# A change to a kernel

A Trainium2 kernel in Tile for eight cores. Each change is traced through the code before it is run; then its result is given, and at the end why.

## The inputs

From the reference program:

~~~python
D_MODEL = 1024
BATCH = 1
SEQ = 256
DEPTH = 2
CHUNK = 64
WINDOW = 128
WIN_CHUNKS = WINDOW // CHUNK
WIN_KEYS = WIN_CHUNKS * CHUNK
ATTN_WIDTH = D_MODEL // 2
POOL_WIDTH = D_MODEL - ATTN_WIDTH
HEAD_DIM = 64
N_Q_HEADS = ATTN_WIDTH // HEAD_DIM
N_KV_HEADS = 2
Q_PER_KV = N_Q_HEADS // N_KV_HEADS
KV_WIDTH = N_KV_HEADS * HEAD_DIM
POOL_WINDOWS = (2, 4, 8, 16)
N_POOL_GROUPS = len(POOL_WINDOWS)
POOL_GROUP_WIDTH = POOL_WIDTH // N_POOL_GROUPS
IN_WIDTH = ATTN_WIDTH + 2 * KV_WIDTH + POOL_WIDTH
D_FF = 2816
N_EXPERTS = 8
TOP_K = 2
N_DENSE = (DEPTH + 1) // 2
N_MOE = DEPTH // 2
RMS_EPS = 1e-6
kernel_name = "hybrid_swa_sink_pool_moe_sandwich"
_drawn_inputs = setup_float32
def setup_float32(seed: int = 0) -> dict:
    key = jax.random.key(0)
    ks = jax.random.split(key, 20)
    f = jnp.float32
    def nrm(k, shape, fan_in):
        return jax.random.normal(k, shape, f) * (fan_in ** -0.5)
    def gain(k, shape):
        return 1.0 + 0.1 * jax.random.normal(k, shape, f)
    return {
        "x": jax.random.normal(ks[0], (BATCH, SEQ, D_MODEL), f),
        "pre_mix_gain": gain(ks[1], (DEPTH, D_MODEL)),
        "w_in": nrm(ks[2], (DEPTH, D_MODEL, IN_WIDTH), D_MODEL),
        "attn_sinks": jax.random.normal(ks[3], (DEPTH, N_Q_HEADS), f),
        "pool_w": nrm(ks[4], (DEPTH, N_POOL_GROUPS, POOL_GROUP_WIDTH, POOL_GROUP_WIDTH), POOL_GROUP_WIDTH),
        "pool_scale": gain(ks[5], (DEPTH, POOL_WIDTH)),
        "attn_out_gain": gain(ks[6], (DEPTH, ATTN_WIDTH)),
        "pool_out_gain": gain(ks[7], (DEPTH, POOL_WIDTH)),
        "w_out": nrm(ks[8], (DEPTH, D_MODEL, D_MODEL), D_MODEL),
        "post_mix_gain": gain(ks[9], (DEPTH, D_MODEL)),
        "pre_ffn_gain": gain(ks[10], (DEPTH, D_MODEL)),
        "post_ffn_gain": gain(ks[11], (DEPTH, D_MODEL)),
        "dense_w_gate": nrm(ks[12], (N_DENSE, D_MODEL, D_FF), D_MODEL),
        "dense_w_up": nrm(ks[13], (N_DENSE, D_MODEL, D_FF), D_MODEL),
        "dense_w_down": nrm(ks[14], (N_DENSE, D_FF, D_MODEL), D_FF),
        "moe_router": nrm(ks[15], (N_MOE, D_MODEL, N_EXPERTS), D_MODEL),
        "moe_w_gate": nrm(ks[16], (N_MOE, N_EXPERTS, D_MODEL, D_FF), D_MODEL),
        "moe_w_up": nrm(ks[17], (N_MOE, N_EXPERTS, D_MODEL, D_FF), D_MODEL),
        "moe_w_down": nrm(ks[18], (N_MOE, N_EXPERTS, D_FF, D_MODEL), D_FF),
    }
def setup_float32(seed=0):
    import zlib
    import numpy as np
    out = dict(_drawn_inputs(seed))
    spreads = {}
    factors = {}
    for name, (base, spread) in spreads.items():
        noise = np.random.default_rng([zlib.crc32(name.encode()), seed]).standard_normal(out[name].shape)
        drawn = base * np.exp(spread * noise) if base else spread * noise
        out[name] = __import__('jax').numpy.asarray(drawn.astype(out[name].dtype))
    for name, factor in factors.items():
        out[name] = (out[name] * factor).astype(out[name].dtype)
    return out
def setup_inputs():
    return {k: jnp.asarray(v).astype(jnp.bfloat16) for k, v in setup_float32(0).items()}
~~~

## The kernel

This version passes the check below. Parts that the changes do not touch are left out, as marked.

~~~python
import ml_dtypes
import numpy as np
from concourse import bass, mybir
BF = mybir.dt.bfloat16
F16 = mybir.dt.float16
F32 = mybir.dt.float32
ACT = mybir.ActivationFunctionType
ALU = mybir.AluOpType
AX = mybir.AxisListType
C8 = ("core_a", "core_b", "hbm")
G8 = [list(range(8))]
EPS = 1e-6
CAP = 128
CAP_LOW = 96
FF = 2816
ASC = 2.0**-6
def input_shard_spec():
    return {
        "pool_w": (None, ("core_a", "core_b"), None, "hbm"),
        "pool_scale": (None, C8),
        "attn_sinks": (None, C8),
        "dense_w_gate": (None, None, C8),
        "dense_w_up": (None, None, C8),
        "dense_w_down": (None, C8, None),
        "moe_w_gate": (None, C8, None, None),
        "moe_w_up": (None, C8, None, None),
        "moe_w_down": (None, C8, None, None),
    }
def _tables():
    p = np.arange(128)
    bias = np.full((8, 128, 512), -1e30, np.float32)
    for h in range(8):
        slope = 2.0 ** -(h + 1)
        for a, off in ((0, 0), (1, 256)):
            nk = 128 if a == 0 else 256
            t = a * 128 + p[:, None]
            s = np.arange(nk)[None, :]
            n = t // 64
            ok = (s // 64 == n) | (s // 64 == n - 1)
            bias[h, :, off : off + nk] = np.where(ok, -slope * np.abs(t - s), -1e30)
    pt = np.zeros((8, 128, 384), np.float32)
    for c in range(8):
        w = (2, 4, 8, 16)[c // 2]
        t = np.arange(256)
        cnt = np.minimum(t + 1, w)
        m = ((t[None, :] - t[:, None] >= 0) & (t[None, :] - t[:, None] < w)) / cnt[None, :]
        m = m - np.eye(256)
        pt[c, :, 0:256] = m[0:128, :]
        pt[c, :, 256:384] = m[128:256, 128:256]
    c16 = np.zeros((128, 128 + 64 + 128), np.float32)
    c16[:, 0:128] = np.eye(128)
    for a in range(2):
        for i in range(16):
            c16[p % 16 == i, 128 + a * 32 + a * 16 + i] = 1.0 / ASC
    c16[:, 192:] = np.arange(128)[None, :] - 512
    cb = np.zeros((128, 258), np.float32)
    cb[:, 0:2] = (p[:, None] // 64) == np.arange(2)[None, :]
    cb[:, 2:130] = (p[:, None] < p[None, :]) - 512.0 * np.eye(128)
    cb[:, 130:] = ((p[:, None] % 32) == (p[None, :] % 32)) / 1024.0
    return (
        bias.astype(ml_dtypes.bfloat16),
        pt.astype(np.float16),
        c16.astype(np.float16),
        cb.astype(ml_dtypes.bfloat16),
        (np.arange(4)[:, None] == p[None, :] // 32).astype(ml_dtypes.bfloat16),
    )
def kernel(tc, ins, outs):
    nc = tc.nc
    out = outs[0]
    tb_bias, tb_pt, tb_16, tb_b, tb_j = [nc.inline_tensor(t, name=f"tab{i}") for i, t in enumerate(_tables())]
    pid = nc.sync.partition_id()
    with tc.sbuf_pool(name="sb", bufs=1) as sb, tc.psum_pool(name="ps", bufs=1) as ps, tc.manual_schedule():
        def bank(k, name, dt=F32, cols=512):
            return ps.tile([128, cols], dt, name=name, tag=f"b{k}")
        nc.scalar.preload_act_table_set("natural_log_exp_and_others")
        zt = sb.tile([128, 512], BF, name="zt")
        nc.vector.memset(zt[:], 0.0)
        ones = sb.tile([128, 128], BF, name="ones")
        nc.gpsimd.memset(ones[:], 1.0)
        epst = sb.tile([128, 1], F32, name="epst")
        nc.vector.memset(epst[:], EPS)
        eps4 = sb.tile([128, 4], F32, name="eps4")
        nc.vector.memset(eps4[:, 0:3], 0.0)
        nc.vector.memset(eps4[:, 3:4], EPS)
        def after(dma, ins):
            tc.add_manual_dep(
                dma.ins, ins.ins.name, mybir.DependencyInfo(mybir.DependencyClass.Sync, mybir.DependencyReason.DATA), reason="pacing"
            )
        x0 = sb.tile([128, 2, 1024], BF, name="x0", tag="big", bufs=2)
        xsrc = ins["x"][0].rearrange("(a p) d -> p a d", p=128)
        nc.sync.dma_start(out=x0[:, 0], in_=xsrc[:, 0])
        nc.scalar.dma_start(out=x0[:, 1], in_=xsrc[:, 1])
        c16 = sb.tile([128, 320], F16, name="c16")
        nc.scalar.dma_start(out=c16[:], in_=tb_16[:, :])
        ident = c16[:, 0:128]
        iota = c16[:, 192:320]
        gr = sb.tile([24, 128], BF, name="gr")
        gpy = sb.tile([128, 24], F32, name="gpy")
        nc.scalar.dma_start(out=gr[0:8], in_=ins["pre_mix_gain"][0].rearrange("(k p) -> k p", p=128))
        nc.gpsimd.dma_start(out=gr[8:24, 0:64], in_=ins["attn_out_gain"].rearrange("l (r p) -> (l r) p", p=64))
        nc.gpsimd.dma_start(out=gr[8:24, 64:128], in_=ins["pool_out_gain"].rearrange("l (r p) -> (l r) p", p=64))
        def load_win(l):
            w = sb.tile([128, 8, 320], BF, name=f"win{l}", tag="win", bufs=2)
            src = ins["w_in"][l].rearrange("(k p) f -> p k f", p=128)
            nc.sync.dma_start(out=w[:, :, 0:64], in_=src[:, :, bass.ds(pid * 64, 64)])
            win.append(w)
            def rest():
                d = nc.sync.dma_start(out=w[:, :, 64:128], in_=src[:, :, bass.ds((pid // 4) * 64 + 512, 64)])
                nc.sync.dma_start(out=w[:, :, 128:192], in_=src[:, :, bass.ds((pid // 4) * 64 + 640, 64)])
                nc.sync.dma_start(out=w[:, :, 192:320], in_=src[:, :, bass.ds((pid // 2) * 128 + 768, 128)])
                return d
            return rest
        def load_wout(l):
            w = sb.tile([128, 8, 1024], BF, name=f"wout{l}", tag="wout")
            wout.append(w)
            src = ins["w_out"][l].rearrange("(b r p) f -> b p r f", b=2, p=64)
            def part(q0, q1):
                return [
                    nc.sync.dma_start(out=w[b * 64 : (b + 1) * 64, q * 2 : q * 2 + 2], in_=src[b, :, q * 2 : q * 2 + 2])
                    for q in range(8)
                    for b in range(2)
                    if q0 <= q * 2 + b < q1
                ][0]
            return part
        win, wout, wout_rest, win_rest = [], [], [], []
        load_win(0)()
        bias = sb.tile([128, 2, 256], BF, name="bias")
        nc.sync.dma_start(out=bias[:].rearrange("p a k -> p (a k)"), in_=tb_bias[bass.ds(pid, 1)].rearrange("o p f -> p (o f)"))
        pt = sb.tile([128, 384], F16, name="pt")
        nc.sync.dma_start(out=pt[:], in_=tb_pt[bass.ds(pid, 1)].rearrange("o p f -> p (o f)"))
        xo_b = sb.tile([128, 256], BF, name="xo_b")
        nc.sync.dma_start(out=xo_b[:], in_=ins["x"][0, bass.ds(pid * 32, 32)].rearrange("t (j c) -> j t c", j=4))
        c32 = sb.tile([128, 128], F32, name="c32")
        cb = sb.tile([128, 258], BF, name="cb")
        poolw = sb.tile([128, 2, 64], BF, name="poolw")
        psc = sb.tile([128, 2], F32, name="psc")
        snk = sb.tile([128, 2], F32, name="snk")
        wr = sb.tile([128, 8, 8], BF, name="wr")
        wr8 = sb.tile([8, 1024], BF, name="wr8", tag="act2")
        gL = {}
        with nc.allow_non_contiguous_dma(reason="small"):
            nc.gpsimd.dma_start(out=snk[:], in_=ins["attn_sinks"].rearrange("l o -> o l").broadcast_to([128, 2]))
            nc.gpsimd.dma_start(out=psc[64:128], in_=ins["pool_scale"].rearrange("l p -> p l"))
            nc.sync.dma_start(out=poolw[:], in_=ins["pool_w"].rearrange("l o p f -> p l (o f)"))
            nc.sync.dma_start(out=cb[:], in_=tb_b[:, :])
        indj = sb.tile([4, 128], BF, name="indj")
        nc.gpsimd.dma_start(out=indj[:], in_=tb_j[:, :])
        g4t = sb.tile([4, 4, 2, 256], BF, name="g4t", tag="mact")
        g4 = {}
        for i, key in enumerate(("post_mix_gain", "pre_ffn_gain", "post_ffn_gain", "pre_mix_gain")):
            g4[key] = g4t[:, i]
            nc.gpsimd.dma_start(out=g4[key], in_=ins[key].rearrange("l (j c) -> j l c", j=4))
        nc.gpsimd.tensor_copy(c32[:], cb[:, 130:258])
        def spread_gains(copy, k, *keys):
            pg = bank(k, f"pgain{keys[0][0]}{keys[0][1]}")
            g = sb.tile([128, len(keys), 256], BF, name=f"g_{keys[0][0]}{keys[0][1]}")
            for i, (key, l) in enumerate(keys):
                nc.tensor.matmul(pg[:, i * 256 : (i + 1) * 256], lhsT=indj[:], rhs=g4[key][:, l, :], start=True, stop=True)
                gL[key, l] = g[:, i, :]
            copy(g[:].rearrange("p i c -> p (i c)"), pg[:, 0 : len(keys) * 256])
        nc.gpsimd.dma_start(out=wr8[:], in_=ins["moe_router"][0].rearrange("(k p) e -> k (p e)", p=128))
        def spread_router(k):
            pw = bank(k, "pwr")
            for e in range(8):
                nc.tensor.matmul(
                    pw[:, e * 8 : (e + 1) * 8],
                    lhsT=wr8[:].rearrange("k (p e) -> k e p", e=8)[:, e],
                    rhs=ident[0:8, 0:8],
                    start=True,
                    stop=True,
                )
            nc.vector.tensor_copy(wr[:], pw[:, 0:64].rearrange("p (e k) -> p k e", e=8))
        wout0_part = load_wout(0)
        wout0_part(0, 7)
        dg = sb.tile([128, 8, 352], BF, name="dg", tag="dgu", bufs=2)
        du = sb.tile([128, 8, 352], BF, name="du", tag="dgu", bufs=2)
        dd = sb.tile([128, 3, 1024], BF, name="dd", tag="dd")
        def load_dense(ins_after):
            after(wout0_part(7, 8), ins_after)
            nc.sync.dma_start(out=dg[:], in_=ins["dense_w_gate"][0].rearrange("(k p) f -> p k f", p=128))
            nc.sync.dma_start(out=du[:], in_=ins["dense_w_up"][0].rearrange("(k p) f -> p k f", p=128))
            nc.sync.dma_start(out=dd[:, 0:2], in_=ins["dense_w_down"][0, 0:256].rearrange("(k p) f -> p k f", p=128))
            nc.sync.dma_start(out=dd[0:96, 2], in_=ins["dense_w_down"][0, 256:352])
            win_rest.append(load_win(1))
        CH = [(0, 6), (6, 12), (12, 18), (18, 22)]
        wg = sb.tile([128, 8, FF], BF, name="wg")
        wu = sb.tile([128, 8, FF], BF, name="wu")
        WD = [(0, 3, "wdp", 1), (3, 2, "dgu", 2), (5, 2, "dgu", 2), (7, 3, "dd", 1), (10, 2, "win", 2), (12, 2, "win", 2), (14, 8, "wout", 1)]
        wd, wtiles = {}, {}
        def moe_pieces():
            sg = ins["moe_w_gate"][0, 0].rearrange("(k p) f -> p k f", p=128)
            su = ins["moe_w_up"][0, 0].rearrange("(k p) f -> p k f", p=128)
            sd = ins["moe_w_down"][0, 0].rearrange("(k p) f -> p k f", p=128)
            for b, e in CH:
                f = slice(b * 128, e * 128)
                for w, src in ((wg, sg), (wu, su)):
                    for k in range(8):
                        yield nc.sync.dma_start(out=w[:, k, f], in_=src[:, k, f])
            for b, n, tag, nb in WD:
                w = sb.tile([128, n, 1024], BF, name=f"wd{b}", tag=tag, bufs=nb)
                wtiles[b] = w
                for i in range(n):
                    wd[b + i] = w[:, i]
            for c0, cn in RANGES:
                f = slice(c0, c0 + cn)
                for b, n, *_ in WD:
                    for i in range(0, n, 4):
                        e = min(n, i + 4)
                        yield nc.sync.dma_start(out=wtiles[b][:, i:e, f], in_=sd[:, b + i : b + e, f])
        pieces = moe_pieces()
        def prefetch(n, ins_after):
            for i in range(n):
                d = next(pieces, None)
                if d is not None and i == 0 and ins_after is not None:
                    after(d, ins_after)
        n_id = [0]
        def yg_of(l):
            return gpy[:, 8 + 8 * l : 16 + 8 * l]
        def t(shape, dt, tag):
            n_id[0] += 1
            return sb.tile(shape, dt, name=f"{tag}_{n_id[0]}", tag=tag)
        def bcast(dst, src, tag, **kw):
            with tc.collective(replica_groups=G8, shared_outs=[dst], sems=1) as cc:
                (r,) = cc.sems
                inc = cc.remote_dma_broadcast_einops(dst, src, remote_sem=r, **kw)
                cc.wait_inc(r, inc, acquire=[dst])
        def inv_sqrt(src, scale, shape, tag):
            ln = t(shape, F32, tag + "_ln")
            nc.scalar.activation(ln[:], src, ACT.Ln, scale=scale, bias=epst[:])
            r = t(shape, F32, tag)
            nc.scalar.activation(r[:], ln[:], ACT.Exp, scale=-0.5)
            return r
        def keep_warm(n, k):
            pw = bank(k, f"pw{n_id[0]}_{k}")
            n_id[0] += 1
            for _ in range(n):
                nc.tensor.matmul(pw[:], lhsT=zt[:, 0:128], rhs=zt[:], start=True, stop=True)
        def pad(n, k):
            pw = bank(k, f"pad{n_id[0]}_{k}")
            n_id[0] += 1
            for _ in range(n):
                nc.tensor.matmul(pw[:, 0:64], lhsT=zt[:, 0:128], rhs=zt[:, 0:64], start=True, stop=True)
        def sum_sq(x, st, c):
            sq = t([128, 256], BF, "junk")
            nc.scalar.activation(sq[:], x, ACT.Square, accum_out=st[:, c : c + 1])
        def new_stats():
            return t([128, 4], F32, "stats")
        def post_and_pre(x_old, st, f, f_act, key, l, key2, l2, spread):
# ... lines 249 to 254 left out
            if spread:
                vg = sb.tile([128, 256], F32, name=f"vg{l}{key}", tag="mth", bufs=2)
                nc.vector.tensor_tensor(vg[:], v[:], gL[key2, l2], op=ALU.mult)
                xog = sb.tile([128, 256], F32, name=f"xog{l}{key}", tag="mth", bufs=2)
# ... lines 259 to 273 left out
            if spread:
                nc.vector.scalar_tensor_tensor(h[:], vg[:], r[:, 0:1], xog[:], op0=ALU.mult, op1=ALU.add)
                d2 = sb.tile([128, 128], F16, name=f"d2{l}{key}", tag="ye", bufs=3)
                nc.vector.tensor_scalar(d2[:], ident, r2[:, 0:1], None, op0=ALU.mult)
                return xn, (h, d2, lambda: nc.vector.scalar_tensor_tensor(xn[:], v[:], r[:, 0:1], x_old, op0=ALU.mult, op1=ALU.add))
            nc.vector.scalar_tensor_tensor(xn[:], v[:], r[:, 0:1], x_old, op0=ALU.mult, op1=ALU.add)
            nc.vector.scalar_tensor_tensor(h[:], xn[:], r2[:, 0:1], gL[key2, l2], op0=ALU.mult, op1=ALU.mult)
            return xn, h
        def send_T(h, tag, on_sent):
            hT = t([128, 2, 128], F16, f"hTo{tag}")
            h, d2, then = h if tag != "e" else (h, ident, lambda: None)
            pT = [bank(6 + c2, f"pT{tag}{c2}") for c2 in range(2)]
            for c2 in range(2):
                nc.tensor.matmul(pT[c2][:, 0:128], lhsT=h[:, c2 * 128 : (c2 + 1) * 128], rhs=d2[:] if tag != "e" else ident, start=True, stop=True)
            nc.vector.tensor_copy(hT[:, 0], pT[0][:, 0:128])
            then()
            on_sent(nc.scalar.copy(hT[:, 1], pT[1][:, 0:128]))
            if tag == "e":
                keep_warm(1, 3)
                return hT
            keep_warm(5 if tag == "f0" else 7, 3)
            hA = [sb.tile([128, 8, 128], F16, name=f"hA{tag}{c2}", tag="bigh", bufs=6) for c2 in range(2)]
            with tc.collective(replica_groups=G8, shared_outs=[hA[0][:], hA[1][:]], sems=2) as cc:
                incs = [
                    cc.remote_dma_broadcast_einops(hA[c2][:], hT[:, c2], remote_sem=cc.sems[c2], repeat="R p f -> S p R f")
                    for c2 in range(2)
                ]
                for c2 in range(2):
                    cc.wait_inc(cc.sems[c2], incs[c2], acquire=[hA[c2][:]])
            return hA
        KS = (0, 2, 4, 6, 1, 3, 5, 7)
        def mix(l, rhs, proj_vu, x_old, st, key2, l2):
            w = win[l]
            s2 = [bank((4, 6)[a], f"s{l}{a}") for a in range(2)]
            nc.vector.tensor_copy(bias[:, 0, 128:129], snk[:, l : l + 1])
            nc.vector.tensor_copy(bias[:, 1, 0:1], snk[:, l : l + 1])
            def add_bias():
                for a in range(2):
                    nk = 129 if a == 0 else 256
                    nc.tensor.matmul(s2[a][:, 0:nk], lhsT=ident, rhs=bias[:, a, 0:nk], start=True, stop=False)
            if l:
                add_bias()
            pq = bank(0, f"pq{l}")
            pk = bank(1, f"pk{l}")
            for k in KS:
                nc.tensor.matmul(pq[0:64, 0:256], lhsT=w[:, k, 0:64], rhs=rhs(k), start=(k == KS[0]), stop=(k == KS[-1]))
                nc.tensor.matmul(
                    pk[64:128, 0:256], lhsT=w[:, k, 64:128], rhs=rhs(k), start=(k == KS[0]), stop=(k == KS[-1]), tile_position=(0, 64)
                )
            if l == 0:
                add_bias()
            pvu = [bank(2 + a, f"pvu{l}{a}") for a in range(2)]
            proj_vu(pvu[0], w, 0, 0, 3)
            qT = t([64, 256], F16, "qT")
            kT = t([64, 256], F16, "kT")
            nc.scalar.activation(qT[:], pq[0:64, 0:256], ACT.Copy, scale=0.125)
            nc.vector.tensor_copy(kT[:], pk[64:128, 0:256])
            nc.tensor.matmul(s2[0][:, 0:128], lhsT=qT[:, 0:128], rhs=kT[:, 0:128], start=False, stop=True)
            nc.tensor.matmul(s2[1][:, 64:256], lhsT=qT[:, 128:256], rhs=kT[:, 64:256], start=False, stop=True)
            proj_vu(pvu[0], w, 0, 3, 8)
            proj_vu(pvu[1], w, 1, 0, 8)
            vu = t([128, 2, 192], F16, "vu")
            nm = t([128, 2], F32, "nm")
            for a in range(2):
                nk = 129 if a == 0 else 256
                nc.vector.reduce_max(nm[:, a : a + 1], s2[a][:, 0:nk], axis=AX.X, negate=True)
            e = t([128, 2, 256], F16, "e")
            den = t([128, 2], F32, "den")
            ri = t([128, 2], F32, "ri")
            pr = t([128, 2, 256], F16, "pr")
            for a in range(2):
                nk = 129 if a == 0 else 256
                nc.scalar.activation(e[:, a, 0:nk], s2[a][:, 0:nk], ACT.Exp, bias=nm[:, a : a + 1], accum_out=den[:, a : a + 1])
            nc.vector.tensor_copy(vu[:, 0], pvu[0][:, 0:192])
            nc.scalar.copy(vu[:, 1], pvu[1][:, 0:192])
            for a in range(2):
                nc.vector.reciprocal(ri[:, a : a + 1], den[:, a : a + 1])
                nk = 128 * (a + 1)
                nc.vector.tensor_scalar(pr[:, a, 0:nk], e[:, a, 0:nk], ri[:, a : a + 1], None, op0=ALU.mult)
            ppool = bank(5, f"ppool{l}")
            nc.tensor.matmul(ppool[:, 0:256], lhsT=vu[:, 0, 64:192], rhs=pt[:, 0:256], start=True, stop=False)
            nc.tensor.matmul(ppool[:, 128:256], lhsT=vu[:, 1, 64:192], rhs=pt[:, 256:384], start=False, stop=True)
            ppT = [bank(4, f"ppT{l}0", F16, 384), bank(7, f"ppT{l}1", F16, 384)]
            pT = t([128, 384], F16, "pT")
            nc.tensor.transpose(ppT[0][:, 0:128], pr[:, 0, 0:128], ident)
            for b in range(2):
                nc.tensor.transpose(ppT[1][:, b * 128 : (b + 1) * 128], pr[:, 1, b * 128 : (b + 1) * 128], ident)
            pooled = t([128, 256], F16, "pooled")
            nc.scalar.copy(pooled[:], ppool[:, 0:256])
            nc.vector.tensor_copy(pT[:, 0:128], ppT[0][:, 0:128])
            nc.vector.tensor_copy(pT[:, 128:384], ppT[1][:, 0:256])
            y = t([128, 8, 32], F16, "y")
            yv = y[:].rearrange("p s t -> p (s t)")
            pyp = bank(5, f"pyp{l}")
            nc.tensor.matmul(pyp[64:128, 0:256], lhsT=poolw[:, l, :], rhs=pooled[:], start=True, stop=True)
            sent = nc.scalar.activation(yv[64:128], pyp[64:128, 0:256], ACT.Copy, scale=psc[64:128, l : l + 1])
            if l == 0:
                sum_sq(x_old, st, 3)
            pya = bank(0, f"pya{l}")
            nc.tensor.matmul(pya[0:64, 0:128], lhsT=vu[:, 0, 0:64], rhs=pT[:, 0:128], start=True, stop=True)
            nc.tensor.matmul(pya[0:64, 128:256], lhsT=vu[64:128, 0, 0:64], rhs=pT[64:128, 128:256], start=True, stop=False)
            nc.tensor.matmul(pya[0:64, 128:256], lhsT=vu[:, 1, 0:64], rhs=pT[:, 256:384], start=False, stop=True)
            nc.vector.tensor_copy(yv[0:64], pya[0:64, 0:256])
            if l == 0:
                load_dense(sent)
                spread_gains(nc.vector.tensor_copy, 4, ("post_mix_gain", 0), ("pre_ffn_gain", 0))
                spread_gains(nc.scalar.copy, 6, ("post_ffn_gain", 0), ("pre_mix_gain", 1))
            else:
                prefetch(12, sent)
            keep_warm(7, 3)
            yr = t([128, 8, 32], F16, "yr")
            bcast(yr[:], y[:], f"y{l}", rearrange="R p S f -> S p R f")
            sq = t([128, 8, 32], BF, "ysq")
            nc.scalar.activation(sq[:], yr[:], ACT.Square)
            ygd = t([128, 8, 32], F16, "ygd")
            nc.vector.tensor_tensor(ygd[:], yr[:], yg_of(l).unsqueeze(2).broadcast_to([128, 8, 32]), op=ALU.mult)
            pss = bank(7, f"pyss{l}")
            for r in range(8):
# ... lines 392 to 419 left out
        RANGES = ((0, 512), (512, 256), (768, 256))
        def exchange_sum(emit, tag, pfs):
            rv = [sb.tile([128, 2, n], F16, name=f"rv{tag}{q}", tag="bigh", bufs=6) for q, (_, n) in enumerate(RANGES)]
            with tc.collective(replica_groups=G8, shared_outs=[r[:] for r in rv], sems=3) as cc:
                incs = []
                for q in range(3):
                    part = emit(q)
                    incs.append(
                        cc.remote_dma_broadcast_einops(
                            rv[q][:], part[:], remote_sem=cc.sems[q], rearrange="R (S i) a f -> S (R i) a f"
                        )
                    )
                for q in range(3):
                    cc.wait_inc(cc.sems[q], incs[q], acquire=[rv[q][:]])
            for q, (c0, n) in enumerate(RANGES):
                for a in range(2):
                    for j in range(n // 256):
                        jj = c0 // 256 + j
                        for pf in pfs:
                            nc.tensor.matmul(
                                pf[jj * 32 : (jj + 1) * 32, 0:256],
                                lhsT=c16[:, 128 + a * 32 : 160 + a * 32],
                                rhs=rv[q][:, a, j * 256 : (j + 1) * 256],
                                start=(a == 0),
# ... lines 444 to 447 left out
        ss0 = sb.tile([128, 2, 2], F32, name="ss0")
        ssum = sb.tile([128, 2], F32, name="ssum")
        hT0 = sb.tile([128, 8, 256], F16, name="hT0", tag="big", bufs=2)
        dr = sb.tile([128, 2, 128], F16, name="dr")
        for a in range(2):
            h0 = sb.tile([128, 2, 512], BF, name=f"h0{a}", tag="bigh", bufs=6)
            nc.scalar.activation(h0[:, 0], x0[:, a, 0:512], ACT.Square, accum_out=ss0[:, a, 0:1])
            nc.vector.scalar_tensor_tensor(
                h0[:, 1], x0[:, a, 512:1024], 1.0, x0[:, a, 512:1024], op0=ALU.mult, op1=ALU.mult, accum_out=ss0[:, a, 1:2]
            )
            nc.vector.tensor_tensor(ssum[:, a : a + 1], ss0[:, a, 0:1], ss0[:, a, 1:2], op=ALU.add)
        rs0 = [inv_sqrt(ssum[:, a : a + 1], 1.0 / 1024, [128, 1], f"rs0{a}") for a in range(2)]
        keep_warm(9, 6)
        pgr = bank(7, "pgr")
        nc.tensor.matmul(pgr[:, 0:24], lhsT=gr[:], rhs=ident[0:24, 0:24], start=True, stop=True)
        for a in range(2):
            nc.vector.tensor_scalar(dr[:, a], ident, rs0[a][:, 0:1], None, op0=ALU.mult)
        nc.vector.tensor_copy(gpy[:], pgr[:, 0:24])
        keep_warm(3, 6)
        for a in range(2):
            for b in range(2):
                pt0 = bank(a * 2 + b, f"pt0{a}{b}")
                for k in range(4):
                    nc.tensor.matmul(
                        pt0[:, k * 128 : (k + 1) * 128],
                        lhsT=x0[:, a, (b * 4 + k) * 128 : (b * 4 + k + 1) * 128],
                        rhs=dr[:, a],
                        start=True,
                        stop=True,
                    )
                nv = 4 if b == 0 else 2 * a
                if nv:
                    nc.vector.tensor_tensor(
                        hT0[:, b * 4 : b * 4 + nv, a * 128 : (a + 1) * 128],
                        pt0[:, 0 : nv * 128].rearrange("p (k f) -> p k f", k=nv),
                        gpy[:, b * 4 : b * 4 + nv].unsqueeze(2).broadcast_to([128, nv, 128]),
                        op=ALU.mult,
                    )
                if b == 1:
                    for k in range(nv, 4):
                        nc.scalar.activation(
                            hT0[:, 4 + k, a * 128 : (a + 1) * 128],
                            pt0[:, k * 128 : (k + 1) * 128],
                            ACT.Copy,
                            scale=gpy[:, 4 + k : 5 + k],
                        )
        def proj_vu0(pvu, w, a, k0, k1):
            for k in range(k0, k1):
                nc.tensor.matmul(
                    pvu[:, 0:192], lhsT=hT0[:, k, a * 128 : (a + 1) * 128], rhs=w[:, k, 128:320], start=(k == 0), stop=(k == 7)
                )
        st = new_stats()
        x1, h = mix(0, lambda k: hT0[:, k, :], proj_vu0, xo_b[:], st, "pre_ffn_gain", 0)
        def after_hf(i):
            after(win_rest[0](), i)
            spread_gains(nc.vector.tensor_copy, 1, ("post_mix_gain", 1), ("pre_ffn_gain", 1))
            spread_gains(nc.vector.tensor_copy, 2, ("post_ffn_gain", 1))
            wout_rest.append(load_wout(1))
            wout_rest[0](0, 7)
            prefetch(1, None)
# ... lines 508 to 510 left out
        def nat(hA, k):
            j, c2 = k // 2, k % 2
            return hA[c2][:, :, j * 32 : (j + 1) * 32]
        nc.scalar.preload_act_table_set("silu_and_others")
        actT = sb.tile([128, 3, 256], F16, name="dact")
        pgu = [bank(3 + m, f"pgu{m}") for m in range(3)]
        def dense_gu(m, z, ks):
            n = 128 if m < 2 else 96
            for k in ks:
                nc.tensor.matmul(
                    pgu[m][0:n, z * 256 : (z + 1) * 256],
                    lhsT=(dg, du)[z][:, k, m * 128 : m * 128 + n],
                    rhs=nat(hF, k),
                    start=(k == KS[0]),
                    stop=(k == KS[-1]),
                )
# ... lines 527 to 543 left out
        def dense_part(q):
            c0, cn = RANGES[q]
            part = sb.tile([128, 2, cn], F16, name=f"part0{q}", tag="bigh", bufs=6)
# ... lines 547 to 573 left out
        def proj_vu1(pvu, w, a, k0, k1):
            for k in KS[k0:k1]:
                j, c2 = k // 2, k % 2
                for r in range(4):
                    nc.tensor.matmul(
                        pvu[r * 32 : (r + 1) * 32, 0:192],
                        lhsT=hM[c2][:, a * 4 + r, j * 32 : (j + 1) * 32],
                        rhs=w[:, k, 128:320],
                        start=(k == KS[0]),
                        stop=(k == KS[-1]),
                        tile_position=(0, r * 32),
                    )
        x3, h = mix(1, lambda k: nat(hM, k), proj_vu1, x2[:], st, "pre_ffn_gain", 1)
        hTo = send_T(h, "e", lambda i: None)
        hall = sb.tile([128, 2, 1024], F16, name="hall", tag="big", bufs=2)
        mk = sb.tile([128, 2], BF, name="mk")
        ge = sb.tile([128, 2], F32, name="ge")
        with tc.collective(replica_groups=G8, shared_outs=[hall[:], mk[:], ge[:]], sems=3) as cc:
# ... lines 592 to 605 left out
            mx = sb.tile([32, 8], F32, name="mx")
            lg = pl[0:32, 0:8]
            got_lg = nc.vector.max(mx[:], lg)
            mkt = sb.tile([32, 8], BF, name="mkt")
# ... lines 610 to 613 left out
            nmx = sb.tile([32, 1], F32, name="nmx")
            nc.vector.tensor_scalar(nmx[:], mx[:, 0:1], -1.0, None, op0=ALU.mult)
            ex = sb.tile([32, 8], F32, name="ex")
            nc.scalar.activation(ex[:], lg, ACT.Exp, bias=nmx[:])
            nc.scalar.preload_act_table_set("silu_and_others")
            gm = sb.tile([32, 8], F32, name="gm")
            dn = sb.tile([32, 1], F32, name="dn")
            nc.vector.scalar_tensor_tensor(gm[:], lg, mx[:, 1:2], ex[:], op0=ALU.is_ge, op1=ALU.mult, accum_out=dn[:])
            rdn = sb.tile([32, 1], F32, name="rdn")
            nc.vector.reciprocal(rdn[:], dn[:])
            gt = sb.tile([32, 8], F32, name="gt")
            nc.vector.tensor_scalar(gt[:], gm[:], rdn[:, 0:1], None, op0=ALU.mult)
            inc2 = cc.remote_dma_broadcast_einops(ge[:], gt[:], remote_sem=cc.sems[2], **rr)
            cc.wait_inc(cc.sems[1], inc1, acquire=[mk[:]])
            cc.wait_inc(cc.sems[0], inc0, acquire=[hall[:]])
            cc.wait_inc(cc.sems[2], inc2, acquire=[ge[:]])
        pqs = {}
        def open_pq(k, qa):
            b = bank(k, f"pq{k}")
            c = 0
            for q, a in qa:
                n = RANGES[q][1]
                pqs[q, a] = b[:, c : c + n]
                c += n
            nc.tensor.matmul(b[:, 0:c], lhsT=zt[:, 0:128], rhs=zt[:, 0:c], start=True, stop=False)
# ... lines 639 to 647 left out
        sel = sb.tile([128, 2, CAP], F16, name="sel")
        selg = sb.tile([128, 2, CAP], F16, name="selg")
        for a in range(2):
            nc.vector.tensor_scalar(sel[:, a], iota[:, 0:CAP], pos[:, a : a + 1], None, op0=ALU.is_equal)
        cnt = sb.tile([128, 1], mybir.dt.int32, name="cnt")
        nc.vector.tensor_copy(cnt[:], pos[:, 2:3])
        hg = sb.tile([128, 8, CAP], F16, name="hg", tag="big", bufs=2)
# ... lines 655 to 677 left out
        posb = sb.tile([128, 2], F32, name="posb")
        nc.vector.tensor_scalar(posb[:], pos[:, 0:2], float(CAP), None, op0=ALU.subtract)
        sT = sb.tile([128, 2, 128], F16, name="sT")
        act = sb.tile([128, 22, CAP], F16, name="mact", tag="mact")
        nc.gpsimd.memset(act[:, :, CAP_LOW:CAP], 0.0)
        def gate_up(cap):
            for gi in range(11):
# ... lines 685 to 702 left out
                th = sb.tile([128, n], F32, name=f"mth{gi}_{cap}", tag="mth", bufs=2)
# ... lines 704 to 713 left out
        def down(q, m0, m1):
            c0, cn = RANGES[q]
            for m in range(m0, m1):
                nc.tensor.matmul(
                    pys[q][0:CAP, 0:cn], lhsT=act[:, m], rhs=wd[m][:, c0 : c0 + cn], start=(m == 0), stop=(m == 21)
                )
        def evac(q):
            cn = RANGES[q][1]
            yes[q] = sb.tile([128, cn], F16, name=f"ye{q}", tag="ye", bufs=3)
            nc.vector.tensor_copy(yes[q][0:CAP], pys[q][0:CAP, 0:cn])
# ... lines 724 to 733 left out
        def overflow_and_down1():
            with tc.If(n_slots > CAP):
                sel2 = sb.tile([128, 2, 128], F16, name="sel2")
                hg2 = sb.tile([128, 8, 128], F16, name="hg2", tag="bigh", bufs=6)
                sT2 = sb.tile([128, 2, 128], F16, name="sT2")
# ... lines 739 to 760 left out
                act2 = sb.tile([128, 22, 128], F16, name="act2", tag="act2")
# ... lines 762 to 777 left out
                ye2 = sb.tile([128, 1024], F16, name="ye2", tag="bigh", bufs=6)
# ... lines 779 to 789 left out
        def moe_part(q):
# ... lines 791 to 796 left out
            elif q == 1:
                pys[2] = bank(5, "py2")
                down(2, 0, 4)
            else:
                down(2, 4, 22)
                evac(2)
            part = sb.tile([128, 2, cn], F16, name=f"part1{q}", tag="bigh", bufs=6)
            for a in range(2):
                nc.tensor.matmul(pqs[q, a], lhsT=sT[0:CAP, a], rhs=yes[q][0:CAP, :], start=False, stop=(q != 1 or a == 1))
            for a in range(2):
                if a:
                    nc.scalar.copy(part[:, a], pqs[q, a])
                else:
                    nc.vector.tensor_copy(part[:, a], pqs[q, a])
            if q == 2:
# ... lines 812 to 817 left out
        v = t([128, 256], F32, "v")
        nc.vector.tensor_tensor(v[:], f, gL["post_ffn_gain", 1], op=ALU.mult)
        pss = bank(7, "pssz")
        nc.tensor.matmul(pss[:, 0:1], lhsT=c32[:, 0:128], rhs=st[:, 0:1], start=True, stop=True)
        r = inv_sqrt(pss[:, 0:1], 1.0, [128, 1], "rstd")
        x4 = sb.tile([128, 256], BF, name="x4")
        nc.vector.scalar_tensor_tensor(x4[:], v[:], r[:, 0:1], x3[:], op0=ALU.mult, op1=ALU.add)
        ob = [sb.tile([128, 2, 512], BF, name=f"ob{hf}", tag="bigh", bufs=6) for hf in range(2)]
        with tc.collective(replica_groups=G8, shared_outs=[o[:] for o in ob], sems=2) as cc:
            incs = [0, 0]
            for j in range(4):
                incs[j // 2] += cc.remote_dma_broadcast_einops(
                    ob[j // 2][:, :, (j % 2) * 256 : (j % 2 + 1) * 256],
                    x4[j * 32 : (j + 1) * 32, :],
                    remote_sem=cc.sems[j // 2],
                    repeat="R (i a) c -> S (R i) a c",
                    sizes={"a": 2},
                )
            for hf in range(2):
                cc.wait_inc(cc.sems[hf], incs[hf], acquire=[ob[hf][:]])
        ov = out[0].rearrange("(p a) d -> p a d", a=2)
        for hf in range(2):
            (nc.scalar, nc.sync)[hf].dma_start(out=ov[:, :, hf * 512 : (hf + 1) * 512], in_=ob[hf][:])
~~~

## The check

Each version is built for the chip and then run in the instruction-level simulator with its race detector on. The run must end, and the outputs must be finite and agree with the reference within bounds. A version can fail by a data race, a semaphore race, a deadlock, NaN or inf, wrong values, a read of memory that it has not written, or a refusal by the build. The simulator fills memory that was never written with NaN and refuses most reads of bytes that still belong to an earlier tile. Tile gives a tile its slot at its first write; tiles of one tag take their slots in the order in which the code first writes them, while other ready work may be reordered; a deadlock over slots is found when the kernel is built. The race detector takes semaphore waits and drains, with what follows from them, as order. Queue order serves between TensorE's matmuls and transposes, except in the row-tile case below; on another engine it does not order a compute instruction's write after an earlier compute instruction's read, whatever the distance. It also counts as data races, when nothing orders them, two engines on one PSUM bank and 32-partition quadrant, reads included; two matmuls from different row tiles of one tiling mode into one bank and quadrant; and two Pool instructions in which different Q7 cores both read or both write the same 16 partitions, the cores being counted from each operand's start partition. A wait on an engine's compute instruction covers its earlier compute instructions. Most reads of SBUF or PSUM bytes last written under another tensor's name are refused, padding included.

## Change 1, to the kernel above

~~~diff
--- before.py
+++ after.py
@@ -28,10 +28,10 @@
     }
 def _tables():
     p = np.arange(128)
-    bias = np.full((8, 128, 512), -1e30, np.float32)
+    bias = np.full((8, 128, 385), -1e30, np.float32)
     for h in range(8):
         slope = 2.0 ** -(h + 1)
-        for a, off in ((0, 0), (1, 256)):
+        for a, off in ((0, 0), (1, 129)):
             nk = 128 if a == 0 else 256
             t = a * 128 + p[:, None]
             s = np.arange(nk)[None, :]
@@ -91,7 +91,7 @@
         nc.sync.dma_start(out=x0[:, 0], in_=xsrc[:, 0])
         nc.scalar.dma_start(out=x0[:, 1], in_=xsrc[:, 1])
         c16 = sb.tile([128, 320], F16, name="c16")
-        nc.scalar.dma_start(out=c16[:], in_=tb_16[:, :])
+        nc.scalar.dma_start(out=c16[:, 0:128], in_=tb_16[:, 0:128])
         ident = c16[:, 0:128]
         iota = c16[:, 192:320]
         gr = sb.tile([24, 128], BF, name="gr")
@@ -124,12 +124,10 @@
             return part
         win, wout, wout_rest, win_rest = [], [], [], []
         load_win(0)()
-        bias = sb.tile([128, 2, 256], BF, name="bias")
-        nc.sync.dma_start(out=bias[:].rearrange("p a k -> p (a k)"), in_=tb_bias[bass.ds(pid, 1)].rearrange("o p f -> p (o f)"))
+        bias = sb.tile([128, 385], BF, name="bias")
+        nc.sync.dma_start(out=bias[:], in_=tb_bias[bass.ds(pid, 1)].rearrange("o p f -> p (o f)"))
         pt = sb.tile([128, 384], F16, name="pt")
         nc.sync.dma_start(out=pt[:], in_=tb_pt[bass.ds(pid, 1)].rearrange("o p f -> p (o f)"))
-        xo_b = sb.tile([128, 256], BF, name="xo_b")
-        nc.sync.dma_start(out=xo_b[:], in_=ins["x"][0, bass.ds(pid * 32, 32)].rearrange("t (j c) -> j t c", j=4))
         c32 = sb.tile([128, 128], F32, name="c32")
         cb = sb.tile([128, 258], BF, name="cb")
         poolw = sb.tile([128, 2, 64], BF, name="poolw")
@@ -171,12 +169,15 @@
                 )
             nc.vector.tensor_copy(wr[:], pw[:, 0:64].rearrange("p (e k) -> p k e", e=8))
         wout0_part = load_wout(0)
+        xo_b = sb.tile([128, 256], BF, name="xo_b")
         wout0_part(0, 7)
         dg = sb.tile([128, 8, 352], BF, name="dg", tag="dgu", bufs=2)
         du = sb.tile([128, 8, 352], BF, name="du", tag="dgu", bufs=2)
         dd = sb.tile([128, 3, 1024], BF, name="dd", tag="dd")
         def load_dense(ins_after):
             after(wout0_part(7, 8), ins_after)
+            nc.sync.dma_start(out=xo_b[:], in_=ins["x"][0, bass.ds(pid * 32, 32)].rearrange("t (j c) -> j t c", j=4))
+            nc.sync.dma_start(out=c16[:, 128:320], in_=tb_16[:, 128:320])
             nc.sync.dma_start(out=dg[:], in_=ins["dense_w_gate"][0].rearrange("(k p) f -> p k f", p=128))
             nc.sync.dma_start(out=du[:], in_=ins["dense_w_up"][0].rearrange("(k p) f -> p k f", p=128))
             nc.sync.dma_start(out=dd[:, 0:2], in_=ins["dense_w_down"][0, 0:256].rearrange("(k p) f -> p k f", p=128))
@@ -204,8 +205,7 @@
             for c0, cn in RANGES:
                 f = slice(c0, c0 + cn)
                 for b, n, *_ in WD:
-                    for i in range(0, n, 4):
-                        e = min(n, i + 4)
+                    for i, e in ((0, 4), (4, 6), (6, 8)) if n == 8 and c0 + cn == 1024 else [(i, min(n, i + 4)) for i in range(0, n, 4)]:
                         yield nc.sync.dma_start(out=wtiles[b][:, i:e, f], in_=sd[:, b + i : b + e, f])
         pieces = moe_pieces()
         def prefetch(n, ins_after):
@@ -305,12 +305,11 @@
         def mix(l, rhs, proj_vu, x_old, st, key2, l2):
             w = win[l]
             s2 = [bank((4, 6)[a], f"s{l}{a}") for a in range(2)]
-            nc.vector.tensor_copy(bias[:, 0, 128:129], snk[:, l : l + 1])
-            nc.vector.tensor_copy(bias[:, 1, 0:1], snk[:, l : l + 1])
+            nc.vector.tensor_copy(bias[:, 128:130], snk[:, l : l + 1].broadcast_to([128, 2]))
             def add_bias():
                 for a in range(2):
                     nk = 129 if a == 0 else 256
-                    nc.tensor.matmul(s2[a][:, 0:nk], lhsT=ident, rhs=bias[:, a, 0:nk], start=True, stop=False)
+                    nc.tensor.matmul(s2[a][:, 0:nk], lhsT=ident, rhs=bias[:, a * 129 : a * 129 + nk], start=True, stop=False)
             if l:
                 add_bias()
             pq = bank(0, f"pq{l}")
@@ -320,14 +319,14 @@
                 nc.tensor.matmul(
                     pk[64:128, 0:256], lhsT=w[:, k, 64:128], rhs=rhs(k), start=(k == KS[0]), stop=(k == KS[-1]), tile_position=(0, 64)
                 )
-            if l == 0:
-                add_bias()
             pvu = [bank(2 + a, f"pvu{l}{a}") for a in range(2)]
             proj_vu(pvu[0], w, 0, 0, 3)
             qT = t([64, 256], F16, "qT")
             kT = t([64, 256], F16, "kT")
             nc.scalar.activation(qT[:], pq[0:64, 0:256], ACT.Copy, scale=0.125)
             nc.vector.tensor_copy(kT[:], pk[64:128, 0:256])
+            if l == 0:
+                add_bias()
             nc.tensor.matmul(s2[0][:, 0:128], lhsT=qT[:, 0:128], rhs=kT[:, 0:128], start=False, stop=True)
             nc.tensor.matmul(s2[1][:, 64:256], lhsT=qT[:, 128:256], rhs=kT[:, 64:256], start=False, stop=True)
             proj_vu(pvu[0], w, 0, 3, 8)
@@ -352,12 +351,12 @@
                 nc.vector.tensor_scalar(pr[:, a, 0:nk], e[:, a, 0:nk], ri[:, a : a + 1], None, op0=ALU.mult)
             ppool = bank(5, f"ppool{l}")
             nc.tensor.matmul(ppool[:, 0:256], lhsT=vu[:, 0, 64:192], rhs=pt[:, 0:256], start=True, stop=False)
-            nc.tensor.matmul(ppool[:, 128:256], lhsT=vu[:, 1, 64:192], rhs=pt[:, 256:384], start=False, stop=True)
             ppT = [bank(4, f"ppT{l}0", F16, 384), bank(7, f"ppT{l}1", F16, 384)]
             pT = t([128, 384], F16, "pT")
             nc.tensor.transpose(ppT[0][:, 0:128], pr[:, 0, 0:128], ident)
             for b in range(2):
                 nc.tensor.transpose(ppT[1][:, b * 128 : (b + 1) * 128], pr[:, 1, b * 128 : (b + 1) * 128], ident)
+            nc.tensor.matmul(ppool[:, 128:256], lhsT=vu[:, 1, 64:192], rhs=pt[:, 256:384], start=False, stop=True)
             pooled = t([128, 256], F16, "pooled")
             nc.scalar.copy(pooled[:], ppool[:, 0:256])
             nc.vector.tensor_copy(pT[:, 0:128], ppT[0][:, 0:128])
@@ -369,11 +368,12 @@
             sent = nc.scalar.activation(yv[64:128], pyp[64:128, 0:256], ACT.Copy, scale=psc[64:128, l : l + 1])
             if l == 0:
                 sum_sq(x_old, st, 3)
-            pya = bank(0, f"pya{l}")
-            nc.tensor.matmul(pya[0:64, 0:128], lhsT=vu[:, 0, 0:64], rhs=pT[:, 0:128], start=True, stop=True)
-            nc.tensor.matmul(pya[0:64, 128:256], lhsT=vu[64:128, 0, 0:64], rhs=pT[64:128, 128:256], start=True, stop=False)
-            nc.tensor.matmul(pya[0:64, 128:256], lhsT=vu[:, 1, 0:64], rhs=pT[:, 256:384], start=False, stop=True)
-            nc.vector.tensor_copy(yv[0:64], pya[0:64, 0:256])
+            pya = [bank(a, f"pya{l}{a}") for a in range(2)]
+            nc.tensor.matmul(pya[0][0:64, 0:128], lhsT=vu[:, 0, 0:64], rhs=pT[:, 0:128], start=True, stop=True)
+            nc.vector.tensor_copy(yv[0:64, 0:128], pya[0][0:64, 0:128])
+            nc.tensor.matmul(pya[1][0:64, 0:128], lhsT=vu[64:128, 0, 0:64], rhs=pT[64:128, 128:256], start=True, stop=False)
+            nc.tensor.matmul(pya[1][0:64, 0:128], lhsT=vu[:, 1, 0:64], rhs=pT[:, 256:384], start=False, stop=True)
+            nc.vector.tensor_copy(yv[0:64, 128:256], pya[1][0:64, 0:128])
             if l == 0:
                 load_dense(sent)
                 spread_gains(nc.vector.tensor_copy, 4, ("post_mix_gain", 0), ("pre_ffn_gain", 0))
@@ -460,16 +460,18 @@
         keep_warm(9, 6)
         pgr = bank(7, "pgr")
         nc.tensor.matmul(pgr[:, 0:24], lhsT=gr[:], rhs=ident[0:24, 0:24], start=True, stop=True)
-        for a in range(2):
-            nc.vector.tensor_scalar(dr[:, a], ident, rs0[a][:, 0:1], None, op0=ALU.mult)
+        nc.vector.tensor_scalar(dr[:, 0], ident, rs0[0][:, 0:1], None, op0=ALU.mult)
         nc.vector.tensor_copy(gpy[:], pgr[:, 0:24])
-        keep_warm(3, 6)
+        nc.vector.tensor_scalar(dr[:, 1], ident, rs0[1][:, 0:1], None, op0=ALU.mult)
+        keep_warm(1, 6)
         for a in range(2):
             for b in range(2):
-                pt0 = bank(a * 2 + b, f"pt0{a}{b}")
+                pts = [bank(a * 2 + b, f"pt0{a}{b}")] * 4
+                if a + b == 2:
+                    pts = pts[:2] + [bank(5, "pt0c")] * 2
                 for k in range(4):
                     nc.tensor.matmul(
-                        pt0[:, k * 128 : (k + 1) * 128],
+                        pts[k][:, k * 128 : (k + 1) * 128],
                         lhsT=x0[:, a, (b * 4 + k) * 128 : (b * 4 + k + 1) * 128],
                         rhs=dr[:, a],
                         start=True,
@@ -479,7 +481,7 @@
                 if nv:
                     nc.vector.tensor_tensor(
                         hT0[:, b * 4 : b * 4 + nv, a * 128 : (a + 1) * 128],
-                        pt0[:, 0 : nv * 128].rearrange("p (k f) -> p k f", k=nv),
+                        pts[0][:, 0 : nv * 128].rearrange("p (k f) -> p k f", k=nv),
                         gpy[:, b * 4 : b * 4 + nv].unsqueeze(2).broadcast_to([128, nv, 128]),
                         op=ALU.mult,
                     )
@@ -487,7 +489,7 @@
                     for k in range(nv, 4):
                         nc.scalar.activation(
                             hT0[:, 4 + k, a * 128 : (a + 1) * 128],
-                            pt0[:, k * 128 : (k + 1) * 128],
+                            pts[k][:, k * 128 : (k + 1) * 128],
                             ACT.Copy,
                             scale=gpy[:, 4 + k : 5 + k],
                         )
@@ -822,19 +824,20 @@
         r = inv_sqrt(pss[:, 0:1], 1.0, [128, 1], "rstd")
         x4 = sb.tile([128, 256], BF, name="x4")
         nc.vector.scalar_tensor_tensor(x4[:], v[:], r[:, 0:1], x3[:], op0=ALU.mult, op1=ALU.add)
-        ob = [sb.tile([128, 2, 512], BF, name=f"ob{hf}", tag="bigh", bufs=6) for hf in range(2)]
-        with tc.collective(replica_groups=G8, shared_outs=[o[:] for o in ob], sems=2) as cc:
-            incs = [0, 0]
-            for j in range(4):
-                incs[j // 2] += cc.remote_dma_broadcast_einops(
-                    ob[j // 2][:, :, (j % 2) * 256 : (j % 2 + 1) * 256],
+        ob = [sb.tile([128, 2, 256], BF, name=f"ob{j}", tag="bigh", bufs=6) for j in range(4)]
+        with tc.collective(replica_groups=G8, shared_outs=[o[:] for o in ob], sems=4) as cc:
+            incs = [
+                cc.remote_dma_broadcast_einops(
+                    ob[j][:],
                     x4[j * 32 : (j + 1) * 32, :],
-                    remote_sem=cc.sems[j // 2],
+                    remote_sem=cc.sems[j],
                     repeat="R (i a) c -> S (R i) a c",
                     sizes={"a": 2},
                 )
-            for hf in range(2):
-                cc.wait_inc(cc.sems[hf], incs[hf], acquire=[ob[hf][:]])
+                for j in range(4)
+            ]
+            for j in range(4):
+                cc.wait_inc(cc.sems[j], incs[j], acquire=[ob[j][:]])
         ov = out[0].rearrange("(p a) d -> p a d", a=2)
-        for hf in range(2):
-            (nc.scalar, nc.sync)[hf].dma_start(out=ov[:, :, hf * 512 : (hf + 1) * 512], in_=ob[hf][:])
+        for j in range(4):
+            (nc.scalar, nc.sync)[j % 2].dma_start(out=ov[:, :, j * 256 : (j + 1) * 256], in_=ob[j][:])
~~~

### Trace

**Step 1. Hunks in order.**
- `_tables`: the bias table shrinks from 512 to 385 columns, and the second block moves from 256 to 129.
- `c16`: the early load covers columns 0:128 only.
- `bias` becomes `[128, 385]`. The load of `xo_b` is removed from the opening loads.
- `xo_b` is now declared after `load_wout(0)`. Its DMA, and one for `c16[:, 128:320]`, sit inside `load_dense`.
- `moe_pieces`: the eight-row tile in the last range is cut into three pieces instead of two.
- `mix`: one sink copy into columns 128:130, new bias indices, `add_bias` for l=0 moved behind the qT and kT copies.
- `mix`: the second `ppool` matmul moves behind the transposes (bank 5 against banks 4 and 7).
- `mix`: `pya` is split over banks 0 and 1, with two copies into `yv`.
- Start: the order of `dr` and `gpy` changes, `keep_warm(3, 6)` becomes 1, and `pt0` for a=1, b=1 uses banks 3 and 5.
- End: `ob` becomes four tiles of tag `bigh`, with four semaphores and four output DMAs.

**Step 2. Bias layout.** Is a column lost or shifted? Block a=0 fills columns 0..127, and column 128 stays -1e30. Block a=1 fills 129..384, which ends at 385. The copy writes `bias[:, 128:130]`, so 128 is the sink of a=0 and 129 is key 0 of a=1. Rows 128..255 lie in chunks 2 and 3 and see chunks 1 to 3, so keys 0..63 are masked and column 129 is free for the sink. The matmul reads 0:129 and 129:385. Column 129 starts at byte 258, a multiple of the 2-byte element. The sink's probability in `pr[:, 1, 0]` reaches `ppT[1]`, but `pya[1]` takes only `vu[64:128, 0]` with `pT[64:128, 128:256]`, which drops key 0. The layout agrees.

**Step 3. Moved `add_bias`.** Could `start=True` wipe a score? For l=0 it now runs just before the two score matmuls with `start=False`, on banks 4 and 6, and TensorE writes land in issue order. The last earlier tile on bank 6 is a `keep_warm`, and nothing printed sits on bank 4 between. The order is bias, then scores.

**Step 4. `c16` halves.** Who reads columns 128:320 early? `ident` is 0:128 and is used from the start. The columns 128:192 are read in `exchange_sum`, and `iota` for `sel`. Both come after `mix(0, ...)`, where `load_dense(sent)` issues the second DMA. The writer precedes the readers as far as the printed lines show.

**Step 5. `xo_b`.** Its only printed writer is now `nc.sync.dma_start(out=xo_b[:], in_=ins["x"]...)` in `load_dense`. Who reads it first? `mix(0, ..., xo_b[:], st, ...)` passes it as `x_old`. Inside `mix` the lines run:
`sent = nc.scalar.activation(yv[64:128], ...)`
`if l == 0: sum_sq(x_old, st, 3)`
then the three `pya` matmuls and two copies, then `if l == 0: load_dense(sent)`.

`sum_sq` issues `nc.scalar.activation(sq[:], x, ACT.Square, accum_out=st[:, c : c + 1])`, which reads all of `xo_b`. That read is written in the code before the DMA. Does a line close it? Dependencies follow the order of the code, so Tile sees a read followed by a write: the DMA would be held behind the read, never the read behind the DMA. `after(wout0_part(7, 8), ins_after)` only paces a weight piece, and it is attached to `sent`, which is before `sum_sq`. Tag `xo_b` has no earlier tile, and no memset of it is printed. So the Square reads 256 columns on 128 partitions that nothing has written.

**Step 6. What that read does.** Even if the slot could be fixed without a write, the bytes would be the fill of never-written memory, or those of another tile. Either is refused as a read of unwritten memory. Otherwise NaN would enter `st[:, 3]`. Since the first write assigns the slot, the builder might also stop on a tile with no slot yet. Its behaviour there is not shown.

**Step 7. `ppool` and `pya`.** The `ppool` group stays open on bank 5 while transposes write banks 4 and 7. The bits are cleared per bank, so the partial sum survives. `pya[1]` takes tag b1 after `pk`, whose reader `kT` is earlier. The group in bank 1 is K=64 from partition 64 with `start=True`, then K=128 with `start=False`, the same pair as before in another bank. The copies cover `yv[0:64]` columns 0:128 and 128:256, all 256.

**Step 8. `pt0`.** For a=0, b=0 all four k go to bank 0. For a=0, b=1 they go to bank 1, nv=0, and ScalarE reads four blocks there. For a=1, b=1 the blocks 0 and 1 sit in bank 3 and are read by VectorE, while blocks 2 and 3 sit in bank 5 at columns 256:512 and are read by ScalarE. Each read matches a write. Splitting the two readers by bank also keeps them from colliding. `gpy` is written before both readers.

**Step 9. Pieces.** The count was 64 + 3 × 8 = 88 and is now 89. If the prefetch calls added up to exactly 88, the last piece would never load. Some `prefetch` calls are left out, so this stays open and is not used. The three row ranges 0:4, 4:6 and 6:8 do cover the tile.

**Step 10. Output.** Four `ob` tiles of 128 × 2 × 256 bf16 fit the six `bigh` slots, whose tiles reach 2048 bytes per partition (`hA`), against 1024 here. Earlier `rv` tiles are read before `x4`. Each tile has its own semaphore, wait and column range j × 256, so the four stores cover 1024 columns.

**Step 11. Weighing.** The fault in Step 5 does not depend on timing: the code reads `xo_b` before its only write. It arises in the first `mix`, ahead of the open count in Step 9. The forecast is a refused read of never-written memory. A stop in the builder or NaN in `st` are the lesser alternatives.

Verdict before the run: it reads memory that it has not written, or goes out of bounds (chance of passing: 3 in 100).

### Result

The version read memory that it had not written, or went out of bounds.

~~~text
concourse.bass_interp.WorkerFailure: Worker process crashed during simulation: 1 (exit code 1), 2 (exit code 1), 3 (exit code 1), 4 (exit code 1), 5 (exit code 1), 6 (exit code 1), 7 (exit code 1), 8 (exit code 1)
Worker 1 raised RuntimeError: Attempt to read data for sbuf tensor xo_b_154 (id: 27) accessed memory that's uninitialized
(The other workers' errors are in this exception's `raised`, and on stderr.)
~~~

## Trying a fix

Step 5 found this fault: worker 1's uninitialized sbuf tensor `xo_b_154` (id 27) is `x_old` in `sum_sq(x_old, st, 3)`, ahead of its only load in `load_dense(sent)`. The load must precede `mix(0, ...)`; beside the moved declaration it still leaves the opening group.

~~~diff
--- before.py
+++ after.py
@@ -171,4 +171,5 @@
         wout0_part = load_wout(0)
         xo_b = sb.tile([128, 256], BF, name="xo_b")
+        nc.sync.dma_start(out=xo_b[:], in_=ins["x"][0, bass.ds(pid * 32, 32)].rearrange("t (j c) -> j t c", j=4))
         wout0_part(0, 7)
         dg = sb.tile([128, 8, 352], BF, name="dg", tag="dgu", bufs=2)
@@ -177,5 +178,4 @@
         def load_dense(ins_after):
             after(wout0_part(7, 8), ins_after)
-            nc.sync.dma_start(out=xo_b[:], in_=ins["x"][0, bass.ds(pid * 32, 32)].rearrange("t (j c) -> j t c", j=4))
             nc.sync.dma_start(out=c16[:, 128:320], in_=tb_16[:, 128:320])
             nc.sync.dma_start(out=dg[:], in_=ins["dense_w_gate"][0].rearrange("(k p) f -> p k f", p=128))
~~~

The DMA fills all 128 partitions and 256 columns before the Square in code order, so Tile makes the read wait for it. No tile is added and the space total stays. `c16[:, 128:320]` is still written before its printed readers. The chief remaining risk is the count of 89 pieces against left-out `prefetch` calls, followed by the four output tiles; neither looks likely to fail. Chance of passing: 87 in 100.

The patched version passed the check.

The run confirms the cause: with the DMA before `wout0_part(0, 7)`, no read is refused and the check passes (not run on a chip). The patch cures the fault and gives up only the load's place behind `sent`. The text before the run asked for more than the rule does: the load need not precede `mix(0, ...)`, only `sum_sq(x_old, st, 3)` inside it, which is the first printed read of `xo_b`. No second place to mend shows in the printed lines. No other hunk was tested alone.

## Why change 1 failed

The deciding rule is the check's own: no read of memory never written. Tile takes dependencies from the order in which accesses are traced, so a write traced later cannot protect an earlier read. Before the change, the opening DMA protected the Square. On a chip (not run) the Square would sum the squares of whatever SBUF held into `st[:, 3]`: a wrong statistic, not a checker's objection; the lines that consume it are left out.

The trace in hindsight. The forecast was right. Step 5 decided it, by placing `sum_sq(x_old, st, 3)` before `load_dense(sent)`, and it holds. The numbers recount: 64 + 24 = 88 pieces, 89 after the extra cut; 128 + 1 + 256 = 385 bias columns; 2048 bytes per `hA` tile against 1024 per `ob` tile. Step 6 left a stop in the builder possible; the result settles that the kernel built and the simulator refused the read. Step 9 rested on left-out `prefetch` calls, and Step 4 on left-out calls of `exchange_sum`. The patched version keeps the 89 pieces and the late `c16[:, 128:320]` load, so neither fails this check.

To carry over. When a change moves a load later, find where it is now traced (for a load inside a helper, at the helper's call). Then check that every read of the bytes that it alone writes, including one through a parameter such as `x_old`, is traced after it, since Tile orders accesses as they are traced.
